# A change to a kernel

A Trainium2 kernel in raw Bass. Each change is traced through the code before it is run; then its result is given, and at the end why.

## The inputs

From the reference program:

~~~python
D_MODEL = 1024
BATCH = 1
SEQ = 2048
DEPTH = 1
CONV_CH = D_MODEL // 2
CONV_K = 3
N_HEADS = 8
HEAD_DIM = 64
ATTN_W = N_HEADS * HEAD_DIM
Q_BLOCK = 128
IN_WIDTH = 3 * CONV_CH + 3 * ATTN_W + 2 * D_MODEL
N_EXPERTS = 16
N_GROUPS = 4
EXPERTS_PER_GROUP = N_EXPERTS // N_GROUPS
TOP_K = 2
EXPERT_FF = 512
MOE_BLOCK = 128
LN_EPS = 1e-5
DN_ALPHA = (2 * DEPTH) ** 0.25
DN_BETA = (8 * DEPTH) ** -0.25
kernel_name = 'hybrid_conv_stickbreak_groupmoe_deepnorm_adaln'
_drawn_inputs = setup_inputs
def setup_inputs(seed: int = 0) -> dict:
    key = jax.random.key(seed)
    ks = jax.random.split(key, 20)
    nrm = lambda k, shape: jax.random.normal(k, shape, jnp.float32)
    col_scale = jnp.concatenate([
        jnp.ones((2 * CONV_CH,), jnp.float32), jnp.full((CONV_CH,), DN_BETA, jnp.float32),
        jnp.ones((2 * ATTN_W,), jnp.float32), jnp.full((ATTN_W,), DN_BETA, jnp.float32),
        jnp.ones((2 * D_MODEL,), jnp.float32)])
    return {
        'x': nrm(ks[0], (BATCH, SEQ, D_MODEL)),
        'c': nrm(ks[1], (BATCH, D_MODEL)),
        'w_ada': nrm(ks[2], (DEPTH, D_MODEL, 6 * D_MODEL)) * D_MODEL ** -0.5,
        'b_ada': 0.02 * nrm(ks[3], (DEPTH, 6 * D_MODEL)),
        'w_in': nrm(ks[4], (DEPTH, D_MODEL, IN_WIDTH)) * D_MODEL ** -0.5 * col_scale,
        'w_conv': nrm(ks[5], (DEPTH, CONV_K, CONV_CH)) * CONV_K ** -0.5,
        'w_a': nrm(ks[6], (DEPTH, CONV_CH, D_MODEL)) * CONV_CH ** -0.5,
        'w_b': nrm(ks[7], (DEPTH, ATTN_W, D_MODEL)) * ATTN_W ** -0.5,
        'w_o': nrm(ks[8], (DEPTH, D_MODEL, D_MODEL)) * D_MODEL ** -0.5 * DN_BETA,
        'ln1_g': 1.0 + 0.02 * nrm(ks[9], (DEPTH, D_MODEL)),
        'ln1_b': 0.02 * nrm(ks[10], (DEPTH, D_MODEL)),
        'w_router': nrm(ks[11], (D_MODEL, N_EXPERTS)) * D_MODEL ** -0.5,
        'b_router': 0.01 * nrm(ks[12], (N_EXPERTS,)),
        'w_gate': nrm(ks[13], (DEPTH, N_EXPERTS, D_MODEL, EXPERT_FF)) * D_MODEL ** -0.5,
        'w_up': nrm(ks[14], (DEPTH, N_EXPERTS, D_MODEL, EXPERT_FF)) * D_MODEL ** -0.5,
        'w_down': nrm(ks[15], (DEPTH, N_EXPERTS, EXPERT_FF, D_MODEL)) * EXPERT_FF ** -0.5 * DN_BETA,
        'ln2_g': 1.0 + 0.02 * nrm(ks[16], (DEPTH, D_MODEL)),
        'ln2_b': 0.02 * nrm(ks[17], (DEPTH, D_MODEL)),
    }
def setup_inputs(seed=0):
    import zlib
    import numpy as np
    out = dict(_drawn_inputs(seed))
    spreads = {}
    factors = {}
    for name, (base, spread) in spreads.items():
        noise = np.random.default_rng([zlib.crc32(name.encode()), seed]).standard_normal(out[name].shape)
        drawn = base * np.exp(spread * noise) if base else spread * noise
        out[name] = __import__('jax').numpy.asarray(drawn.astype(out[name].dtype))
    for name, factor in factors.items():
        out[name] = (out[name] * factor).astype(out[name].dtype)
    return out
~~~

## The kernel

This version passes the check below. Parts that the changes do not touch are left out, as marked.

~~~python
from contextlib import ExitStack
import concourse.bass as bass
from concourse import mybir
F32 = mybir.dt.float32
F32R = mybir.dt.float32r
I32 = mybir.dt.int32
U32 = mybir.dt.uint32
ALU = mybir.AluOpType
ACT = mybir.ActivationFunctionType
AX = mybir.AxisListType
P = 128
NB = 512
D = 1024
S = 2048
KD = D // P
NT = S // P
TB = S // NB
CH = 512
HEADS = 8
HD = 64
AW = HEADS * HD
KC = CH // P
E = 16
# ... lines 24 to 32 left out
FIRST_MOD = 2 * D // NB
SH1, SC1, G1, SH2, SC2, G2 = (KD * i for i in range(6))
class Scope:
# ... lines 36 to 38 left out
    def sb(self, name, shape, dt=F32):
        return self.ctx.enter_context(self.nc.sbuf_tensor(f"{self.tag}_{name}", shape, dt))
    def ps(self, name, shape, dt=F32):
        return self.ctx.enter_context(self.nc.psum_tensor(f"{self.tag}_{name}", shape, dt))
    def sem(self, name):
        sem = self.nc.alloc_semaphore(f"{self.tag}_{name}")
        self.used.append(sem)
        return sem
# ... lines 47 to 50 left out
def f32(ap):
    return ap.bitcast(F32)
def mod_products(pe, out, column, w, csilu):
    for m in range(NB // P):
        for k in range(KD):
            mm = pe.matmul(out[:, column + m:column + m + 1], w[:, k, m * P:(m + 1) * P], csilu[:, k:k + 1],
# ... lines 57 to 61 left out
def product(pe, out, pairs, first, last):
    for n, (a, b) in enumerate(pairs):
        mm = pe.matmul(out, a, b, start=first and n == 0, stop=last and n == len(pairs) - 1,
                       skip_group_check=True)
    return mm
def modulation(nc, used, keep, c, w_ada, b_ada, w_conv):
# ... lines 68 to 70 left out
    with ExitStack() as ctx:
# ... lines 72 to 79 left out
        w_in = [s.sem(f"w_in{i}") for i in range(FIRST_MOD)]
        block = ctx.enter_context(nc.Block())
        w_view = w_ada.rearrange("l (k p) (b n) -> (l p) b k n", p=P, n=NB)
# ... lines 83 to 96 left out
        def _(pe):
# ... lines 98 to 101 left out
            for i in range(FIRST_MOD):
                pe.wait_ge(w_in[i], 16)
                mm = mod_products(pe, p_mod, i * NB // P, w[:, i], csilu)
# ... lines 105 to 120 left out
def modulated_input(nc, used, keep, x, u_hi, u_lo):
    ident, mod = keep["ident"], keep["mod"]
    with ExitStack() as ctx:
# ... lines 124 to 138 left out
        def _(pe):
            for g in range(TB):
                pe.wait_ge(x_in[g % 2], 16 * (g // 2 + 1))
                for k in range(KD):
# ... lines 143 to 145 left out
                    for t in range(NB // P):
                        mm = pe.transpose(p_t[:, n % 4, t * P:(t + 1) * P], xr[:, g % 2, t, k * P:(k + 1) * P], ident[:])
# ... lines 148 to 170 left out
def input_projection(nc, used, keep, u_hi, u_lo, w_in, qkv_hi, qkv_lo, conv_t, gate_t):
    conv_cols = keep["conv_cols"]
    with ExitStack() as ctx:
        s = Scope(nc, ctx, "in", used)
        raw = s.sb("raw", [P, 2, KD, P])
        w_hi = s.sb("w_hi", [P, 2, KD, P], F32R)
        w_lo = s.sb("w_lo", [P, 2, KD, P], F32R)
# ... lines 178 to 181 left out
        acc = s.ps("acc", [P, 2, TB, NB])
        raw_in = [s.sem(f"raw_in{i}") for i in range(2)]
        stored = [s.sem(f"stored{i}") for i in range(2)]
        hi_done, lo_done, pe_done = s.sem("hi_done"), s.sem("lo_done"), s.sem("pe_done")
        act_out, dve_out, conv_step, padded = (s.sem(n) for n in ("act_out", "dve_out", "conv_step", "padded"))
        block = ctx.enter_context(nc.Block())
        w_view = w_in.rearrange("l (k p) n -> (l p) k n", p=P)
# ... lines 189 to 243 left out
        def _(pe):
            def tile(t, par):
                pe.wait_ge(lo_done, t + 1)
                for k in range(KD):
                    for w, us in ((w_hi, (u_hi, u_lo)), (w_lo, (u_hi,))):
                        for n, u in enumerate(us):
                            for tb in range(TB):
                                mm = pe.matmul(acc[:, par, tb], w[:, par, k], u[:, k, bank(tb)],
# ... lines 252 to 334 left out
        def _(dve):
# ... lines 336 to 356 left out
            with dve.Fori(0, KC // 2) as i:
                for half in range(2):
# ... lines 359 to 379 left out
                    dve.wait_ge(pe_done, t + 3)
                    dve.wait_ge(stored[half], 16 * (QKV + i))
# ... lines 382 to 389 left out
def attention(nc, used, keep, qkv_hi, qkv_lo, w_ada, o_t, mod_rows):
    ident, mod, csilu, marks = keep["ident"], keep["mod"], keep["csilu"], keep["marks"]
    PAIR = 2 * P
    SCALE = HD ** -0.5
    ZW = 2 * NB
# ... lines 395 to 399 left out
    ZB, TR = 2, 2
# ... lines 401 to 406 left out
    with ExitStack() as ctx:
# ... lines 408 to 427 left out
        m = {n: s.sem(n) for n in names}
        qk_in = [s.sem(f"qk_in{i}") for i in range(2)]
        o_stored = [s.sem(f"o_stored{i}") for i in range(2)]
# ... lines 431 to 443 left out
        def _(sp):
            for i in range(2):
                sp.sem_inc(o_stored[i], 16)
            def load_qk(h, sl):
                for half in range(2):
                    rows = slice(half * HD, (half + 1) * HD)
                    src = (qkv_hi, qkv_lo)[half]
                    sp.dma_start(f32(q_parts[rows, sl]), src[bass.ds(h * HD, HD), :]).then_inc(qk_in[sl], 16)
                    sp.dma_start(f32(k_hi[rows, sl]), qkv_hi[bass.ds(h * HD + AW, HD), :]).then_inc(qk_in[sl], 16)
                    sp.dma_start(f32(k_lo[rows, sl]), qkv_lo[bass.ds(h * HD + AW, HD), :]).then_inc(qk_in[sl], 16)
# ... lines 454 to 483 left out
        def _(pool):
# ... lines 485 to 489 left out
            pool.tensor_copy(mask[:], mask_f[:]).then_inc(m["const_done"], 1)
            pool.tensor_copy(ident_r[:], ident[:]).then_inc(m["const_done"], 1)
            pool.memset(rest[:], 1.0).then_inc(m["const_done"], 1)
# ... lines 493 to 501 left out
        def _(pe):
            pe.sem_inc(m["o_done"], 2)
            pe.wait_ge(m["const_done"], 3)
            def scores(h, sl, t, banks):
                w = (t + 1) * P
                q = q_parts[:, sl, t * P:(t + 1) * P]
                for c in banks:
# ... lines 509 to 514 left out
                    mm = pe.matmul(out, q, k_lo[:, sl, a:b], start=False, stop=b < w, skip_group_check=True)
                    if b == w:
                        mm = pe.matmul(p_z[:, n % ZB, b - u * ZW - P:b - u * ZW], ident_r[:], mask[:],
                                       start=False, stop=True, skip_group_check=True)
                    if b == min(w, (u + 1) * ZW):
                        mm.then_inc(m["z_done"], 1)
            def turn_values(h):
                pe.wait_ge(m["v_in"], 32 * h + 32)
                for n in range(VB):
                    pe.wait_ge(m["lo_done"], h * NR + n + 1)
                    for j in range(4):
                        mm = pe.transpose(p_t[:, n % TR, j * P:(j + 1) * P],
                                          v_stack[:, (4 * n + j) * P:(4 * n + j + 1) * P], ident[:])
                    mm.then_inc(m["turned"], 1)
            def turn(h, t, r):
# ... lines 530 to 533 left out
                for j in range(4 * r, min(4 * r + 4, t + 1)):
                    mm = pe.transpose(p_t[:, n % TR, (j - 4 * r) * P:(j - 4 * r + 1) * P],
                                      wt[:, PLACE[t] + j * P:PLACE[t] + (j + 1) * P], ident[:])
                mm.then_inc(m["turned"], 1)
            def values(h, sl, g, blocks):
                for j in blocks:
# ... lines 540 to 543 left out
                    for n, part in enumerate((wt_hi, wt_lo)):
                        mm = pe.matmul(p_o[:, g % 2, first:PAIR], v_parts[:, sl, j], part[:, g % 2, j, first:PAIR],
                                       start=j == 0 and n == 0, stop=j == 2 * g + 1 and n == 1, skip_group_check=True)
                    if j == 2 * g + 1:
                        mm.then_inc(m["o_done"], 1)
# ... lines 549 to 554 left out
            def run_head(i, sl, more):
                h = 2 * i + sl
                for t in range(NT):
# ... lines 558 to 569 left out
                    if t in MOD_AT:
                        n = MOD_AT.index(t)
                        pe.wait_ge(m["mod_in"], 32 * h + (16 * n + 16))
                        for c in range(MOD_W // P):
                            out = p_o[:, 0, bass.ds((2 * h + n) * (MOD_W // P) + (PAIR + c), 1)]
                            for k in range(KD):
                                mm = pe.matmul(out, w_mod[:, k, c * P:(c + 1) * P], csilu[:, k:k + 1],
                                               start=k == 0, stop=k == KD - 1, skip_group_check=True)
                        mm.then_inc(m["mod_done"], 1)
# ... lines 579 to 586 left out
        def _(act):
            act.sem_inc(m["z_used"], ZB)
            act.wait_ge(m["const_done"], 3)
# ... lines 590 to 608 left out
            def copy_values(h, sl):
                for n in range(VB):
                    act.wait_ge(m["turned"], h * NR + n + 1)
                    act.activation(v_parts[:, sl, 4 * n:4 * n + 2], p_t[:, n % TR, 0:2 * P].rearrange(
                        "p (j d) -> p j d", d=P), ACT.Copy).then_inc(m["hi_done"], 1)
# ... lines 614 to 626 left out
        def _(dve):
            dve.sem_inc(m["lo_done"], TR)
            dve.sem_inc(m["o_used"], 2)
            dve.memset(zero[:], 0.0).then_inc(m["o_low"], 1)
            dve.wait_ge(m["o_low"], 1)
            def scan(h, t):
# ... lines 633 to 635 left out
                dve.tensor_tensor_scan(r[:, ::-1], r[:, ::-1], zero[:].to_broadcast([P, w]), 1.0, ALU.mult, ALU.max
                                       ).then_inc(m["scan_done"], 1)
            def low(h, t):
                for r in range(GROUPS[t]):
                    n = VB + GR_BEFORE[t] + r
                    j, k = 4 * r, min(4 * r + 4, t + 1)
                    cols = (slice(None), t // 2 % 2, slice(j, k), slice(t % 2 * P, (t % 2 + 1) * P))
                    dve.wait_ge(m["hi_done"], h * NR + n + 1)
                    dve.tensor_tensor(wt_lo[cols], p_t[:, n % TR, 0:(k - j) * P].rearrange("p (j t) -> p j t", t=P),
                                      f32(wt_hi[cols]), ALU.subtract).then_inc(m["lo_done"], 1)
            def output(h, g):
# ... lines 647 to 651 left out
                dve.tensor_tensor(o_out[:, g % 2], p_o[0:HD, g % 2, 0:PAIR], low_half[:], ALU.add
# ... lines 653 to 677 left out
            dve.wait_ge(m["mod_done"], 2 * HEADS)
            dve.tensor_tensor(mod[:, n:NJ], mod[:, n:NJ], p_o[:, 0, PAIR:PAIR + NJ - n], ALU.add
                              ).then_inc(m["mod_step"], 1)
            dve.wait_ge(m["mod_step"], 1)
            dve.tensor_scalar(mod[:, SC2:SC2 + KD], mod[:, SC2:SC2 + KD], 1.0, None, ALU.add
                              ).then_inc(m["mod_step"], 1)
            dve.wait_ge(m["row_turned"], 1)
# ... lines 685 to 770 stand in the diff
                pool.sem_inc(stored[i], 16)
            with pool.Fori(0, TB) as tb:
# ... lines 773 to 779 stand in the diff
        self.n, self.half, self.quarter = 4 * i + o, 2 * i + o // 2, i + o // 4
        self.s2, self.s4 = o % 2, o % 4
        self.live = not isinstance(i, int) or 0 <= 4 * i + o < NT
        self.i, self.o = i, o
    def __add__(self, k):
        return Tile(self.i, self.o + k)
def pipeline(eng, step, lag):
    for o in range(4):
        step(Tile(0, o))
    with eng.Fori(1, NT // 4 - 1) as i:
        for o in range(4):
            step(Tile(i, o))
    for o in range(4 + lag):
        step(Tile(NT // 4 - 1, o))
class Chain:
    def __init__(self, eng, sem, base):
        self.eng, self.sem, self.base, self.n = eng, sem, base, 0
    def link(self, ins, mark=None):
        self.n += 1
        ins.then_inc(self.sem, 1)
        if mark is None:
            self.eng.wait_ge(self.sem, self.base + self.n)
        else:
            wait_apart(self.eng, mark, self.sem, self.base + self.n)
# ... lines 804 to 812 stand in the diff
        xt, y, x1t = s.sb("xt", [P, 2, D]), s.sb("y", [P, D]), s.sb("x1t", [P, 2, D])
        u2, u2t = s.sb("u2", [P, 4, D]), s.sb("u2t", [P, KD, P])
        g1r, ln_g, ln_b, sc2r, sh2r = (s.sb(n, [P, D]) for n in ("g1r", "ln_g", "ln_b", "sc2r", "sh2r"))
        wr, br = s.sb("wr", [P, KD, E]), s.sb("br", [P, E])
        stats, mv = s.sb("stats", [P, 2, 6]), s.sb("mv", [P, 2])
        var, rstd, minus_half = s.sb("var", [P, 1]), s.sb("rstd", [P, 1]), s.sb("minus_half", [P, 1])
        tri, ones = s.sb("tri", [P, P]), s.sb("ones", [P, P])
# ... lines 820 to 829 left out
        all_dest, shift = s.sb("all_dest", [P, 2 * NT]), s.sb("shift", [P, E])
        both, seen = s.sb("both", [P, 2, E]), s.sb("seen", [P, 2, E])
        picked, gates, g_sum = s.sb("picked", [P, 2, E]), s.sb("gates", [P, 2]), s.sb("g_sum", [P, 1])
        place, at, dest_f = s.sb("place", [P, E]), s.sb("at", [P, 2, E]), s.sb("dest_f", [P, 2])
        dest_now = s.sb("dest_now", [P, 2, 2], U32)
        n_rows, n_blk, tab_i, tab_f = (s.sb("n_rows", [P, E]), s.sb("n_blk", [P, E], I32), s.sb("tab_i", [P, E], I32),
# ... lines 836 to 846 stand in the diff
        scattered = [s.sem(f"scattered{i}") for i in range(4)]
        block = ctx.enter_context(nc.Block())
        def mod_row(j):
            return mod_rows[j * P:j * P + D].rearrange("(a d) -> a d", a=1).to_broadcast([P, D])
        @block.sync
        def _(sp):
# ... lines 853 to 875 stand in the diff
                    load_a(t + 2)
                sp.wait_ge(m["x1_done"], t.n + 1)
                sp.dma_start(x1[bass.ds(t.n * P, P), :], x1t[:, t.s2]).then_inc(x1_stored[t.s2], 16)
                if (t + 2).live:
                    load_x(t + 2)
            pipeline(sp, step, 0)
            for i in range(2):
                sp.wait_ge(x1_stored[i], 16 * (NT // 2 + 1))
        @block.tensor
# ... lines 885 to 898 stand in the diff
                                                                 (a_hi[:, t.s2, k], w_lo[:, k, w]),
                                                                 (a_lo[:, t.s2, k], w_hi[:, k, w])), k == 0, k == KD - 1)
                    mm.then_inc(m["mix_done"], 1)
                b = t + -2
                if b.live:
                    pe.wait_ge(m["u2_done"], b.n + 3)
                    pe.wait_ge(m["u2t_done"], b.n + 1)
                    for k in range(KD):
                        mm = pe.transpose(p_t[:, k // 4, k % 4 * P:(k % 4 + 1) * P], u2[:, b.s4, k * P:(k + 1) * P], ident[:])
# ... lines 908 to 913 stand in the diff
                    pe.matmul(p_r[:, 1, 0:E], ones[:], seen[:, c.s2], start=False, stop=True).then_inc(m["ranked"], 1)
# ... lines 915 to 920 stand in the diff
            pipeline(pe, step, 3)
            pe.wait_ge(m["rank_used"], NT + 1)
            pe.matmul(p_r[:, 1, 0:E], ones[:], seen[:, NT % 2], start=True, stop=True).then_inc(m["ranked"], 1)
        @block.scalar
        def _(act):
            act.sem_inc(m["u2t_done"], 1)
            act.sem_inc(m["aff_done"], 1)
            def high(t):
# ... lines 929 to 938 stand in the diff
                b = t + -2
                if b.live:
                    act.wait_ge(m["turned"], b.n + 1)
                    act.wait_ge(m["logits_done"], b.n + 1)
                    for n in range(2):
                        ins = act.activation(u2t[:, 4 * n:4 * n + 4], p_t[:, n].rearrange("p (k t) -> p k t", t=P), ACT.Copy)
# ... lines 945 to 950 left out
        def _(pool):
            pool.sem_inc(m["u2_done"], 2)
# ... lines 953 to 965 left out
            pool.memset(seen[:], 0.0).then_inc(m["const_done"], 1)
            def low(t):
                pool.wait_ge(m["a_hi_done"], t.n + 1)
                pool.tensor_tensor(a_lo[:, t.s2], a_raw[:, t.s2], f32(a_hi[:, t.s2]), ALU.subtract
                                   ).then_inc(m["a_lo_done"], 1)
            low(Tile(0, 0))
            def step(t):
                if (t + 1).live:
                    low(t + 1)
                if t.live:
                    wait_apart(pool, marks["pool"], m["var_done"], t.n + 1)
                    pool.tensor_scalar(var[:], mv[:, 1:2], EPS, None, ALU.add).then_inc(m["var_step"], 1)
# ... lines 978 to 986 left out
                if t.live:
# ... lines 988 to 990 left out
                    pool.tensor_tensor(u2[:, t.s4], x1t[:, t.s2], sc2r[:], ALU.mult).then_inc(m["u2_step"], 1)
                    pool.wait_ge(m["u2_step"], t.n + 1)
                    pool.tensor_tensor(u2[:, t.s4], u2[:, t.s4], sh2r[:], ALU.add).then_inc(m["u2_done"], 1)
            pool.wait_ge(m["const_in"], 16 * 7)
            pipeline(pool, step, 3)
            for i in range(4):
                pool.wait_ge(scattered[i], 32 * (NT // 4))
        @block.vector
        def _(dve):
# ... lines 1000 to 1009 stand in the diff
                ch = Chain(dve, m["a_step"], A_OPS * t.n)
                dve.wait_ge(m["mix_done"], t.n + 3)
                for n in range(2):
                    w = slice(n * NB, (n + 1) * NB)
                    dve.tensor_tensor(y[:, w], p_mix[:, t.s2, n], g1r[:, w], ALU.mult).then_inc(m["mix_used"], 1)
                dve.wait_ge(m["mix_used"], 2 * t.n + 6)
                dve.wait_ge(x_in[t.s2], 16 * t.half + 16)
                ch.link(dve.scalar_tensor_tensor(out=y[:], in0=xt[:, t.s2], scalar=ALPHA, in1=y[:], op0=ALU.mult, op1=ALU.add))
# ... lines 1018 to 1020 left out
            def affine(t):
# ... lines 1022 to 1026 left out
                ch.link(dve.tensor_scalar(x1t[:, t.s2], y[:], mv[:, 0:1], rstd[:], ALU.subtract, ALU.mult))
                ch.link(dve.tensor_tensor(x1t[:, t.s2], x1t[:, t.s2], ln_g[:], ALU.mult))
                dve.tensor_tensor(x1t[:, t.s2], x1t[:, t.s2], ln_b[:], ALU.add).then_inc(m["x1_done"], 1)
            def choose(t):
                ch = Chain(dve, m["r1_step"], R1_OPS * t.n)
                dve.wait_ge(m["aff_done"], t.n + 2)
                ch.link(dve.tensor_tensor(sel[:], aff[:], br[:], ALU.add))
                by_group = sel[:].rearrange("p (g e) -> p g e", g=G)
                ch.link(dve.tensor_tensor(pairs[:], by_group.unsqueeze(3).to_broadcast([P, G, EG, EG]),
                                          by_group.unsqueeze(2).to_broadcast([P, G, EG, EG]), ALU.add))
                ch.link(dve.tensor_tensor(pairs[:], pairs[:], no_twin[:], ALU.add))
                ch.link(dve.tensor_reduce(g_score[:], pairs[:].rearrange("p g a b -> p g (a b)"), AX.X, ALU.max))
                ch.link(dve.tensor_reduce(top[:], g_score[:], AX.X, ALU.max))
                ch.link(dve.scalar_tensor_tensor(out=g_key[:], in0=g_score[:], scalar=top[:], in1=down[:, 0:G],
                                                 op0=ALU.is_ge, op1=ALU.mult))
                ch.link(dve.tensor_reduce(top[:], g_key[:], AX.X, ALU.max))
                ch.link(dve.tensor_scalar(g_off[:], g_key[:], top[:], -BIG, ALU.not_equal, ALU.mult))
                ch.link(dve.tensor_tensor(left[:, 0].rearrange("p (g e) -> p g e", g=G), by_group,
                                          g_off[:].unsqueeze(2).to_broadcast([P, G, EG]), ALU.add))
                for n in range(2):
                    hot = chosen[:, t.s2, n]
                    ch.link(dve.tensor_reduce(top[:], left[:, n], AX.X, ALU.max))
                    ch.link(dve.scalar_tensor_tensor(out=key[:], in0=left[:, n], scalar=top[:], in1=down[:],
                                                     op0=ALU.is_ge, op1=ALU.mult))
                    ch.link(dve.tensor_reduce(top[:], key[:], AX.X, ALU.max))
                    ch.link(dve.tensor_scalar(hot, key[:], top[:], None, ALU.is_equal))
                    if n == 0:
                        ch.link(dve.scalar_tensor_tensor(out=left[:, 1], in0=hot, scalar=-2 * BIG, in1=left[:, 0],
                                                         op0=ALU.mult, op1=ALU.add))
                hots = chosen[:, t.s2]
                ch.link(dve.tensor_tensor(picked[:], hots, aff[:].unsqueeze(1).to_broadcast([P, 2, E]), ALU.mult))
# ... lines 1058 to 1064 left out
                dve.tensor_tensor(both[:, t.s2], hots[:, 0], hots[:, 1], ALU.add).then_inc(m["both_done"], 1)
                dve.wait_ge(m["both_done"], t.n + 1)
                dve.tensor_tensor(seen[:, 1 - t.s2], seen[:, t.s2], both[:, t.s2], ALU.add).then_inc(m["r1_done"], 1)
            def put(t):
                ch = Chain(dve, m["r2_step"], R2_OPS * t.n)
                dve.wait_ge(m["ranked"], t.n + 1)
                dve.tensor_tensor(place[:], p_r[:, 1, 0:E], base[:], ALU.add).then_inc(m["rank_used"], 1)
# ... lines 1072 to 1109 left out
def experts(nc, used, keep, w_gate, w_up, w_down, rows, results):
# ... lines 1111 to 1114 left out
    with ExitStack() as ctx:
# ... lines 1116 to 1130 left out
        m = {n: s.sem(n) for n in names}
        piece_in = [s.sem(f"piece_in{i}") for i in range(PIECES)]
# ... lines 1133 to 1156 left out
        def _(sp):
            def load_weights(e, first=False):
                for i in range(PIECES):
# ... lines 1160 to 1162 left out
                    if a < KD:
                        for g, w in enumerate((w_gate, w_up)):
                            sp.dma_start(gu_raw[:, a:b, g], w.rearrange("l e (k p) f -> (l e) p k f", p=P)[
                                bass.ds(e, 1), :, a:b].rearrange("e p k f -> p (e k) f")).then_inc(piece_in[i], 16)
# ... lines 1167 to 1170 left out
            def load_x(b, row):
                wait_apart(sp, marks["sp"], m["x_turned"], b + 1)
                sp.dma_start(x_raw[:], rows[bass.ds(row, P), :]).then_inc(m["x_in"], 16)
# ... lines 1174 to 1197 left out
            with sp.Fori(end, BLOCKS) as b:
                sp.dma_start(results[bass.ds(b * P, P), :], zeros[:]).then_inc(m["unused_filled"], 16)
            with sp.Fori(0, end):
                sp.sem_inc(m["unused_filled"], 16)
            sp.wait_ge(m["unused_filled"], BLOCKS * 16)
        @block.gpsimd
        def _(pool):
            pool.memset(zeros[:], 0.0).then_inc(m["zeros_set"], 1)
            pool.wait_ge(m["zeros_set"], 1)
            with pool.Fori(0, E) as e:
                at_row = pool.value_load(table[0:1, 2, bass.ds(e, 1)], min_val=0, max_val=E * CAP)
                pool.dma_start(rows[bass.ds(at_row, P), :], zeros[:]).then_inc(m["tails_written"], 16)
# ... lines 1210 to 1212 left out
        def _(pe):
            pe.sem_inc(m["gu_used"], KD)
            pe.sem_inc(m["dn_used"], KF)
            pe.sem_inc(m["x_turned"], 1)
            def turn_x(b):
                pe.wait_ge(m["x_in"], 16 * b + 16)
                for k in range(KD):
                    mm = pe.transpose(p_x[:, k // 4, k % 4 * P:(k % 4 + 1) * P], x_raw[:, k * P:(k + 1) * P], ident[:])
                mm.then_inc(m["x_turned"], 1)
            turn_x(0)
            with pe.Fori(0, E) as e:
                first, end = span(pe, e)
                with pe.If(end > first):
                    with pe.Fori(first, end) as b:
                        pe.wait_ge(m["x_lo_done"], b + 1)
                        for k in range(KD):
                            pe.wait_ge(m["lo_done"], e * CHUNKS + (k + 1))
                            for g in range(2):
                                mm = product(pe, p_gu[:, g], ((x_hi[:, k], gu_hi[:, k, g]), (x_hi[:, k], gu_lo[:, k, g]),
                                                              (x_lo[:, k], gu_hi[:, k, g])), k == 0, k == KD - 1)
                            mm.then_inc(m["gu_used"], 1)
                        turn_x(b + 1)
                        for i in range(2):
                            pe.wait_ge(m["h_done"], 2 * b + (i + 1))
                            for j in range(2):
                                f = 2 * i + j
                                mm = pe.transpose(p_h[:, i, j * P:(j + 1) * P], h[:, f * P:(f + 1) * P], ident[:])
                            mm.then_inc(m["h_turned"], 1)
                        pe.wait_ge(m["y_out"], 2 * b + 2)
                        for k in range(KF):
                            pe.wait_ge(m["h_lo_done"], 2 * b + (k // 2 + 1))
                            pe.wait_ge(m["lo_done"], e * CHUNKS + (KD + k + 1))
                            for n in range(2):
                                w = slice(n * NB, (n + 1) * NB)
                                mm = product(pe, p_y[:, n], ((h_hi[:, k], dn_hi[:, k, w]), (h_hi[:, k], dn_lo[:, k, w]),
                                                             (h_lo[:, k], dn_hi[:, k, w])), k == 0, k == KF - 1)
                            mm.then_inc(m["dn_used"], 1)
        @block.scalar
        def _(act):
            act.sem_inc(m["y_out"], 2)
            act.sem_inc(m["y_stored"], 16)
            def split(e, first, chunks):
                for c in chunks:
                    raw, hi, lo = chunk(c)
# ... lines 1257 to 1264 left out
                    act.activation(hi, raw, ACT.Copy).then_inc(m["hi_done"], 1)
# ... lines 1266 to 1270 left out
            def run_block(b, e_next):
# ... lines 1272 to 1275 left out
                for i in range(2):
                    act.wait_ge(m["h_turned"], 2 * b + (i + 1))
                    act.activation(h_hi[:, 2 * i:2 * i + 2], p_h[:, i, 0:2 * P].rearrange("p (k t) -> p k t", t=P),
                                   ACT.Copy).then_inc(m["h_hi_done"], 1)
# ... lines 1280 to 1284 left out
                for n in range(2):
                    act.activation(y[:, n * NB:(n + 1) * NB], p_y[:, n], ACT.Copy).then_inc(m["y_out"], 1)
                act.wait_ge(m["y_out"], 2 * b + 4)
                act.dma_start(results[bass.ds(b * P, P), :], y[:]).then_inc(m["y_stored"], 16)
# ... lines 1289 to 1298 left out
        def _(dve):
            def split(e, first, chunks):
                for c in chunks:
                    raw, hi, lo = chunk(c)
                    dve.wait_ge(m["hi_done"], e * CHUNKS + (c + 1))
                    dve.tensor_tensor(lo, raw, f32(hi), ALU.subtract).then_inc(m["lo_done"], 1)
            def low_x(b):
                for n in range(2):
                    dve.wait_ge(m["x_hi_done"], 2 * b + (n + 1))
                    part = (slice(None), slice(4 * n, 4 * n + 4))
# ... lines 1309 to 1311 left out
            def run_block(b, e_next):
                for i in range(2):
                    w = slice(i * 256, (i + 1) * 256)
                    dve.wait_ge(m["silu_done"], 2 * b + (i + 1))
                    dve.tensor_tensor(h[:, w], p_gu[:, 1, w], act_g[:, w], ALU.mult).then_inc(m["h_done"], 1)
                for i in range(2):
                    part = (slice(None), slice(2 * i, 2 * i + 2))
# ... lines 1319 to 1329 left out
def combine_norm(nc, used, keep, results, x1, mod_rows, ln2_g, ln2_b, out):
    dest, gate_w, marks = keep["dest"], keep["gate_w"], keep["marks"]
    A_OPS, V_OPS = 5, 2
    with ExitStack() as ctx:
# ... lines 1334 to 1344 left out
        x_in, stored = ([s.sem(f"{n}{i}") for i in range(2)] for n in ("x_in", "stored"))
# ... lines 1346 to 1348 left out
        def _(sp):
            def load_x(t):
                if (t + -2).live:
                    sp.wait_ge(m["summed"], t.n - 1)
                sp.dma_start(xt[:, t.s2], x1[bass.ds(t.n * P, P), :]).then_inc(x_in[t.s2], 16)
# ... lines 1354 to 1447 left out
def hybrid_layer(nc, x, c, w_ada, b_ada, w_in, w_conv, w_a, w_b, w_o, ln1_g, ln1_b, w_router, b_router, w_gate, w_up,
# ... lines 1449 to 1454 left out
    o_t, m_t, x1 = scratch("o_t", [AW, S]), scratch("m_t", [D, S]), scratch("x1", [S, D])
# ... lines 1456 to 1469 left out
            u_hi, u_lo = us.sb("hi", [P, KD, S], F32R), us.sb("lo", [P, KD, S], F32R)
# ... lines 1471 to 1494 left out
~~~

## The check

Each version is built for the chip and then run in the instruction-level simulator with its race detector on. The run must end, and the outputs must be finite and agree with the reference within bounds. A version can fail by a data race, a semaphore race, a deadlock, NaN or inf, wrong values, a read of memory that it has not written, or a refusal by the build. The simulator fills memory that was never written with NaN and refuses most reads of bytes that still belong to an earlier tile.

## Change 1, to the kernel above

~~~diff
--- before.py
+++ after.py
@@ -685,86 +685,121 @@
             dve.tensor_copy(mod_t[:], p_t[0:NJ, 0, 0:P]).then_inc(m["row_out"], 1)
 def branch_outputs(nc, used, keep, conv_t, o_t, gate_t, w_a, w_b, m_t):
     RB = 4
+    WQ = 4
+    QW = D // WQ
     with ExitStack() as ctx:
         s = Scope(nc, ctx, "br", used)
-        w_raw = s.sb("w_raw", [P, 2, KC, D])
-        w_hi, w_lo = s.sb("w_hi", [P, 2, KC, D], F32R), s.sb("w_lo", [P, 2, KC, D], F32R)
+        w_raw = s.sb("w_raw", [P, WQ, 2, KC, QW])
+        w_hi, w_lo = s.sb("w_hi", [P, WQ, 2, KC, QW], F32R), s.sb("w_lo", [P, WQ, 2, KC, QW], F32R)
         b_raw = s.sb("b_raw", [P, 2, KC, NB])
-        b_hi, b_lo = s.sb("b_hi", [P, 2, KC, NB], F32R), s.sb("b_lo", [P, 2, KC, NB], F32R)
+        b_hi, b_lo = s.sb("b_hi", [P, 2, 2, KC, NB], F32R), s.sb("b_lo", [P, 2, 2, KC, NB], F32R)
         gates = s.sb("gates", [P, RB, 2, NB])
-        prod = s.sb("prod", [P, RB, 2, NB])
         acc = s.ps("acc", [P, RB, 2, NB])
-        names = ("w_in", "w_hi_done", "w_lo_done", "b_hi_done", "b_lo_done", "pe_done", "prod_done", "sum_done")
+        names = ("w_hi_done", "w_lo_done", "b_hi_done", "b_lo_done", "pe_done", "prod_done", "sum_done", "b_in")
         m = {n: s.sem(n) for n in names}
-        b_in = s.sem("b_in")
+        w_in = [s.sem(f"w_in{i}") for i in range(WQ)]
         g_in = [s.sem(f"g_in{i}") for i in range(RB)]
         stored = [s.sem(f"stored{i}") for i in range(RB)]
         block = ctx.enter_context(nc.Block())
         gate_v = gate_t.rearrange("(b r) t -> r b t", b=2)
         @block.sync
         def _(sp):
-            for n, w in enumerate((w_a, w_b)):
-                sp.dma_start(w_raw[:, n], w.rearrange("l (k p) n -> (l p) k n", p=P)).then_inc(m["w_in"], 16)
-            with sp.Fori(0, TB) as tb:
-                sp.wait_ge(m["b_lo_done"], 2 * tb + 2)
+            def load_w(q):
+                for n, w in enumerate((w_a, w_b)):
+                    sp.dma_start(w_raw[:, q, n], w.rearrange("l (k p) n -> (l p) k n", p=P)[:, :, q * QW:(q + 1) * QW]
+                                 ).then_inc(w_in[q], 16)
+            def load_b(tb):
                 for n, src in enumerate((conv_t, o_t)):
                     sp.dma_start(b_raw[:, n], src.rearrange("(k p) t -> p k t", p=P)[:, :, bass.ds(tb * NB, NB)]
-                                 ).then_inc(b_in, 16)
+                                 ).then_inc(m["b_in"], 16)
+            def load_gates(tb, d):
+                sp.wait_ge(stored[d % RB], 16 * (tb * (KD // RB) + d // RB + 1))
+                sp.dma_start(gates[:, d % RB], gate_v[d * P:(d + 1) * P, :, bass.ds(tb * NB, NB)]
+                             ).then_inc(g_in[d % RB], 16)
+            load_w(0)
+            load_b(0)
+            load_w(1)
+            for d in range(2):
+                load_gates(0, d)
+            for q in range(2, WQ):
+                load_w(q)
+            for d in range(2, KD):
+                load_gates(0, d)
+            with sp.Fori(1, TB) as tb:
+                sp.wait_ge(m["b_lo_done"], 2 * tb)
+                load_b(tb)
                 for d in range(KD):
-                    sp.wait_ge(m["prod_done"], 2 * (tb * KD + d) + 2)
-                    sp.dma_start(gates[:, d % RB], gate_v[d * P:(d + 1) * P, :, bass.ds(tb * NB, NB)]
-                                 ).then_inc(g_in[d % RB], 16)
+                    load_gates(tb, d)
         @block.tensor
         def _(pe):
-            with pe.Fori(0, TB) as tb:
-                pe.wait_ge(m["w_lo_done"], 2)
-                pe.wait_ge(m["b_lo_done"], 2 * tb + 4)
-                for d in range(KD):
-                    pe.wait_ge(m["prod_done"], 2 * (tb * KD + d) + 2)
-                    for n in range(2):
-                        for k in range(KC):
-                            cols = slice(d * P, (d + 1) * P)
-                            mm = product(pe, acc[:, d % RB, n],
-                                         ((w_hi[:, n, k, cols], b_hi[:, n, k]), (w_hi[:, n, k, cols], b_lo[:, n, k]),
-                                          (w_lo[:, n, k, cols], b_hi[:, n, k])), k == 0, k == KC - 1)
-                    mm.then_inc(m["pe_done"], 1)
+            with pe.Fori(0, TB // 2) as i:
+                for par in range(2):
+                    tb = 2 * i + par
+                    pe.wait_ge(m["b_lo_done"], 2 * tb + 2)
+                    for d in range(KD):
+                        pe.wait_ge(m["w_lo_done"], d * P // QW + 1)
+                        pe.wait_ge(m["prod_done"], 2 * (tb * KD + d) + 2)
+                        q, cols = d * P // QW, slice(d * P % QW, d * P % QW + P)
+                        for n in range(2):
+                            for k in range(KC):
+                                hi, lo = w_hi[:, q, n, k, cols], w_lo[:, q, n, k, cols]
+                                mm = product(pe, acc[:, d % RB, n], ((hi, b_hi[:, par, n, k]), (hi, b_lo[:, par, n, k]),
+                                                                     (lo, b_hi[:, par, n, k])), k == 0, k == KC - 1)
+                        mm.then_inc(m["pe_done"], 1)
         @block.scalar
         def _(act):
-            act.wait_ge(m["w_in"], 32)
-            for n in range(2):
-                act.activation(w_hi[:, n], w_raw[:, n], ACT.Copy).then_inc(m["w_hi_done"], 1)
-            act.sem_inc(m["pe_done"], 1)
-            with act.Fori(0, TB) as tb:
-                act.wait_ge(b_in, 32 * tb + 32)
-                act.wait_ge(m["pe_done"], tb * KD + 1)
+            def high_w(q):
+                act.wait_ge(w_in[q], 32)
+                act.activation(w_hi[:, q], w_raw[:, q], ACT.Copy).then_inc(m["w_hi_done"], 1)
+            def high_b(tb, par):
+                act.wait_ge(m["b_in"], 32 * tb + 32)
                 for n in range(2):
-                    act.activation(b_hi[:, n], b_raw[:, n], ACT.Copy).then_inc(m["b_hi_done"], 1)
+                    act.activation(b_hi[:, par, n], b_raw[:, n], ACT.Copy).then_inc(m["b_hi_done"], 1)
+            def stores(tb):
                 for d in range(KD):
                     act.wait_ge(m["sum_done"], tb * KD + d + 1)
-                    act.dma_start(m_t[d * P:(d + 1) * P, bass.ds(tb * NB, NB)], prod[:, d % RB, 0]
+                    act.dma_start(m_t[d * P:(d + 1) * P, bass.ds(tb * NB, NB)], gates[:, d % RB, 0]
                                   ).then_inc(stored[d % RB], 16)
+            high_w(0)
+            high_b(0, 0)
+            for q in range(1, WQ):
+                high_w(q)
+            with act.Fori(0, TB // 2) as i:
+                high_b(2 * i + 1, 1)
+                stores(2 * i)
+                with act.If(i < TB // 2 - 1):
+                    high_b(2 * i + 2, 0)
+                stores(2 * i + 1)
             for i in range(RB):
                 act.wait_ge(stored[i], 16 * (TB * KD // RB + 1))
         @block.vector
         def _(dve):
             dve.sem_inc(m["prod_done"], 2 * RB)
-            dve.sem_inc(m["b_lo_done"], 2)
-            for n in range(2):
-                dve.wait_ge(m["w_hi_done"], n + 1)
-                dve.tensor_tensor(w_lo[:, n], w_raw[:, n], f32(w_hi[:, n]), ALU.subtract).then_inc(m["w_lo_done"], 1)
-            with dve.Fori(0, TB) as tb:
+            def low_w(q):
+                dve.wait_ge(m["w_hi_done"], q + 1)
+                dve.tensor_tensor(w_lo[:, q], w_raw[:, q], f32(w_hi[:, q]), ALU.subtract).then_inc(m["w_lo_done"], 1)
+            def low_b(tb, par):
                 for n in range(2):
                     dve.wait_ge(m["b_hi_done"], 2 * tb + n + 1)
-                    dve.tensor_tensor(b_lo[:, n], b_raw[:, n], f32(b_hi[:, n]), ALU.subtract
+                    dve.tensor_tensor(b_lo[:, par, n], b_raw[:, n], f32(b_hi[:, par, n]), ALU.subtract
                                       ).then_inc(m["b_lo_done"], 1)
+            def gate(tb):
                 for d in range(KD):
-                    u = tb * KD + d
-                    dve.wait_ge(m["pe_done"], u + 2)
+                    dve.wait_ge(m["pe_done"], tb * KD + d + 1)
                     dve.wait_ge(g_in[d % RB], 16 * (tb * (KD // RB) + d // RB + 1))
-                    dve.wait_ge(stored[d % RB], 16 * (tb * (KD // RB) + d // RB + 1))
                     for n in range(2):
-                        dve.tensor_tensor(prod[:, d % RB, n], acc[:, d % RB, n], gates[:, d % RB, n], ALU.mult
+                        dve.tensor_tensor(gates[:, d % RB, n], acc[:, d % RB, n], gates[:, d % RB, n], ALU.mult
                                           ).then_inc(m["prod_done"], 1)
+            low_w(0)
+            low_b(0, 0)
+            for q in range(1, WQ):
+                low_w(q)
+            with dve.Fori(0, TB // 2) as i:
+                low_b(2 * i + 1, 1)
+                gate(2 * i)
+                with dve.If(i < TB // 2 - 1):
+                    low_b(2 * i + 2, 0)
+                gate(2 * i + 1)
         @block.gpsimd
         def _(pool):
             for i in range(RB):
@@ -773,7 +808,7 @@
                 for d in range(KD):
                     u = tb * KD + d
                     pool.wait_ge(m["prod_done"], 2 * u + 2 + 2 * RB)
-                    pool.tensor_tensor(prod[:, d % RB, 0], prod[:, d % RB, 0], prod[:, d % RB, 1], ALU.add
+                    pool.tensor_tensor(gates[:, d % RB, 0], gates[:, d % RB, 0], gates[:, d % RB, 1], ALU.add
                                        ).then_inc(m["sum_done"], 1)
 class Tile:
     def __init__(self, i, o):
@@ -804,9 +839,10 @@
 def mix_norm_route(nc, used, keep, m_t, w_o, x, mod_rows, ln1_g, ln1_b, w_router, b_router, x1, rows, results):
     ident, dest, gate_w, table, marks = (keep[n] for n in ("ident", "dest", "gate_w", "table", "marks"))
     A_OPS, C_OPS, R1_OPS, R2_OPS = 3, 2, 22, 3
+    WR = 4
     with ExitStack() as ctx:
         s = Scope(nc, ctx, "mix", used)
-        w_raw = s.sb("w_raw", [P, KD // 2, D])
+        w_raw = s.sb("w_raw", [P, WR, D])
         w_hi, w_lo = s.sb("w_hi", [P, KD, D], F32R), s.sb("w_lo", [P, KD, D], F32R)
         a_raw = s.sb("a_raw", [P, 2, KD, P])
         a_hi, a_lo = s.sb("a_hi", [P, 2, KD, P], F32R), s.sb("a_lo", [P, 2, KD, P], F32R)
@@ -836,11 +872,12 @@
                                        s.sb("tab_f", [P, E]))
         tab_l = s.sb("tab_l", [P, E])
         p_mix, p_t, p_r = s.ps("p_mix", [P, 2, 2, NB]), s.ps("p_t", [P, 2, NB]), s.ps("p_r", [P, 2, NB])
-        names = ("const_in", "w_in", "w_hi_done", "w_lo_done", "a_hi_done", "a_lo_done", "mix_done", "mix_used",
+        names = ("const_in", "w_hi_done", "w_lo_done", "a_hi_done", "a_lo_done", "mix_done", "mix_used",
                  "a_step", "c_step", "var_done", "var_step", "rstd_done", "x1_done", "u2_step", "u2_done", "turned",
                  "u2t_done", "logits_done", "aff_done", "r1_step", "recip_done", "both_done", "r1_done", "ranked", "rank_used", "r2_step",
                  "dest_done", "const_step", "const_done", "tail_step")
         m = {n: s.sem(n) for n in names}
+        w_in = [s.sem(f"w_in{i}") for i in range(WR)]
         a_in = [s.sem(f"a_in{i}") for i in range(2)]
         x_in = [s.sem(f"x_in{i}") for i in range(2)]
         x1_stored = [s.sem(f"x1_stored{i}") for i in range(2)]
@@ -853,23 +890,27 @@
             for i in range(2):
                 sp.sem_inc(x1_stored[i], 16)
             w_view = w_o.rearrange("l (k p) n -> (l p) k n", p=P)
-            sp.dma_start(w_raw[:], w_view[:, 0:KD // 2]).then_inc(m["w_in"], 16)
+            def load_w(k):
+                if k >= WR:
+                    sp.wait_ge(m["w_lo_done"], k - WR + 1)
+                sp.dma_start(w_raw[:, k % WR], w_view[:, k]).then_inc(w_in[k % WR], 16)
             def load_a(t):
                 sp.dma_start(a_raw[:, t.s2], m_t.rearrange("(k p) t -> p k t", p=P)[:, :, bass.ds(t.n * P, P)]
                              ).then_inc(a_in[t.s2], 16)
             def load_x(t):
                 sp.dma_start(xt[:, t.s2], x.rearrange("b t d -> (b t) d")[bass.ds(t.n * P, P), :]
                              ).then_inc(x_in[t.s2], 16)
-            for o in range(2):
-                load_a(Tile(0, o))
-                load_x(Tile(0, o))
+            load_a(Tile(0, 0))
+            for k in range(KD):
+                load_w(k)
+            load_x(Tile(0, 0))
+            load_a(Tile(0, 1))
+            load_x(Tile(0, 1))
             for dst, src in ((g1r, mod_row(G1)), (sc2r, mod_row(SC2)), (sh2r, mod_row(SH2)),
                              (ln_g, ln1_g.to_broadcast([P, D])), (ln_b, ln1_b.to_broadcast([P, D])),
                              (wr, w_router.rearrange("(k p) e -> p k e", p=P)),
                              (br, b_router.rearrange("(a e) -> a e", a=1).to_broadcast([P, E]))):
                 sp.dma_start(dst[:], src).then_inc(m["const_in"], 16)
-            sp.wait_ge(m["w_lo_done"], 1)
-            sp.dma_start(w_raw[:], w_view[:, KD // 2:KD]).then_inc(m["w_in"], 16)
             def step(t):
                 if (t + 2).live:
                     sp.wait_ge(m["a_lo_done"], t.n + 1)
@@ -885,14 +926,12 @@
         def _(pe):
             pe.sem_inc(m["mix_done"], 2)
             pe.sem_inc(m["logits_done"], 1)
-            pe.wait_ge(m["w_lo_done"], 2)
-            pe.wait_ge(m["const_done"], 1)
-            pe.wait_ge(m["const_in"], 16 * 7)
             def step(t):
                 if t.live:
                     pe.wait_ge(m["a_lo_done"], t.n + 1)
                     pe.wait_ge(m["mix_used"], 2 * t.n + 2)
                     for k in range(KD):
+                        pe.wait_ge(m["w_lo_done"], k + 1)
                         for n in range(2):
                             w = slice(n * NB, (n + 1) * NB)
                             mm = product(pe, p_mix[:, t.s2, n], ((a_hi[:, t.s2, k], w_hi[:, k, w]),
@@ -908,6 +947,7 @@
                     mm.then_inc(m["turned"], 1)
                 c = t + -3
                 if c.live:
+                    pe.wait_ge(m["const_done"], 1)
                     pe.wait_ge(m["r1_done"], c.n + 2)
                     pe.wait_ge(m["rank_used"], c.n + 1)
                     pe.matmul(p_r[:, 1, 0:E], tri[:], both[:, c.s2], start=True, stop=False)
@@ -915,6 +955,7 @@
                 if b.live:
                     pe.wait_ge(m["u2t_done"], b.n + 2)
                     pe.wait_ge(m["aff_done"], b.n + 1)
+                    pe.wait_ge(m["const_in"], 16 * 7)
                     for k in range(KD):
                         mm = pe.matmul(p_r[:, 0, 0:E], u2t[:, k], wr[:, k], start=k == 0, stop=k == KD - 1)
                     mm.then_inc(m["logits_done"], 1)
@@ -929,10 +970,10 @@
                 act.wait_ge(a_in[t.s2], 16 * t.half + 16)
                 act.wait_ge(m["mix_done"], t.n + 1)
                 act.activation(a_hi[:, t.s2], a_raw[:, t.s2], ACT.Copy).then_inc(m["a_hi_done"], 1)
-            for i in range(2):
-                act.wait_ge(m["w_in"], 16 * i + 16)
-                act.activation(w_hi[:, i * KD // 2:(i + 1) * KD // 2], w_raw[:], ACT.Copy).then_inc(m["w_hi_done"], 1)
             high(Tile(0, 0))
+            for k in range(KD):
+                act.wait_ge(w_in[k % WR], 16 * (k // WR) + 16)
+                act.activation(w_hi[:, k], w_raw[:, k % WR], ACT.Copy).then_inc(m["w_hi_done"], 1)
             def step(t):
                 if (t + 1).live:
                     high(t + 1)
@@ -1000,10 +1041,10 @@
             dve.sem_inc(m["mix_used"], 4)
             dve.sem_inc(m["r1_done"], 1)
             dve.sem_inc(m["rank_used"], 1)
-            for i in range(2):
-                dve.wait_ge(m["w_hi_done"], i + 1)
-                part = (slice(None), slice(i * KD // 2, (i + 1) * KD // 2))
-                dve.tensor_tensor(w_lo[part], w_raw[:], f32(w_hi[part]), ALU.subtract).then_inc(m["w_lo_done"], 1)
+            for k in range(KD):
+                dve.wait_ge(m["w_hi_done"], k + 1)
+                dve.tensor_tensor(w_lo[:, k], w_raw[:, k % WR], f32(w_hi[:, k]), ALU.subtract
+                                  ).then_inc(m["w_lo_done"], 1)
             dve.wait_ge(m["const_in"], 16 * 7)
             dve.wait_ge(m["const_done"], 1)
             def norm(t):
~~~

### Trace

1. Hunks in the diff's order.
- `branch_outputs` allocations: `w_raw/w_hi/w_lo` are re-cut into `WQ = 4` column quarters, `b_hi/b_lo` gain a parity dimension, and `prod` goes. `w_in` becomes four semaphores and `b_in` moves into `m`.
- `branch_outputs` sync: `load_w`, `load_b`, `load_gates`. Block 0 is peeled, then `Fori(1, TB)`.
- tensor: `Fori(0, TB // 2)` with `par`, and the `w_lo_done` wait moves inside `d`.
- scalar: `high_w`, `high_b`, `stores`. `high_b` for the next block runs ahead of the stores.
- vector: `low_w`, `low_b`, `gate`, with the product written in place in `gates`.
- gpsimd: the sum is now in `gates`.
- `mix_norm_route`: `w_raw` becomes a ring of `WR = 4` slices with `w_in[0..3]`. Loads are reordered, PE waits move into the loops, and the ACT and DVE splits go per `k`.

2. Space in `branch_outputs`, per partition. The three w buffers take 4·2·4·256·4 = 32768 bytes each, 98304 in all. `b_raw` takes 16384, `b_hi` and `b_lo` 32768 each, `gates` 16384. The sum is 196608 bytes, 192 KiB. The Trainium skill's SBUF page gives about 208 KiB usable, so 16 KiB remains for the `keep` tensors. Their sizes are in omitted lines. PSUM `acc` is 4·2·2 KiB, all eight banks, unchanged.

3. Weight quarters. `load_w(q)` adds 16 twice to `w_in[q]`, and `high_w` waits for 32, the full count of both DMAs. `low_w(q)` waits `w_hi_done >= q + 1`. PE at `d` waits `w_lo_done >= d * P // QW + 1`: d=0,1 → 1, d=2,3 → 2, d=7 → 4. Columns for d=7 are `d * P % QW` = 896 % 256 = 128, so 128:256 of quarter 3. Every quarter is written before it is read.

4. Could `high_b` overwrite a `b_hi` parity that PE still reads? `high_b(2i+2, 0)` follows `stores(2i)`, whose last wait is `sum_done >= 2i*KD + 8`. That comes from gpsimd after `prod_done`, which comes from DVE after `pe_done` for the same block. `high_b(2i+1, 1)` in a later trip follows `stores(2i-1)` likewise. `b_lo` is rewritten only after `gate` of that parity has waited for `pe_done`. No overlap there.

5. `b_raw` has one copy. `load_b(tb)` sits behind `b_lo_done >= 2 * tb`. At tb=1 that is 2, both halves of block 0 subtracted, and each subtraction waited for its `b_hi_done`. Reads are over before the reload.

6. In-place `gates`: `load_gates(tb, d)` waits `stored[d % RB] >= 16 * (2 * tb + d // 4 + 1)`. The priming is `pool.sem_inc(stored[i], 16)`, one per slot, matched by the final wait `16 * (TB * KD // RB + 1)` = 16·9. For tb=0, d=0..3 the threshold is 16, met by priming. For d=4 it is 16·(0+1+1) = 32, so the store of d=0 must have landed. That protects the buffer, but it is a new dependency of SP on the scalar queue: formerly the gate load waited on `prod_done` alone. The question is whether the scalar queue can issue that store.

7. SP's queue in order: `load_w(0)`, `load_b(0)`, `load_w(1)`, gates d=0,1, `load_w(2)`, `load_w(3)`, gates d=2,3, then gate d=4 with `stored[0] >= 32`. Only after gates 4 to 7 does `sp.Fori(1, TB)` begin, and its first trip issues `load_b(1)`. So at gate d=4, `b_in` can reach only 32.

8. Scalar's queue in order: `high_w(0)`, `high_b(0, 0)` with `b_in >= 32` (met), `high_w(1..3)` (met). Then the trip i=0 opens with `high_b(2 * i + 1, 1)`, that is `high_b(1, 1)`, which waits `b_in >= 32 * 1 + 32` = 64. `stores(0)`, the only source of the second 16 on `stored[0]`, stands behind it on the same queue.

9. The cycle: SP waits for `stored[0] = 32`, held at 16, which needs `stores(0)`. Scalar waits for `b_in = 64`, held at 32, which needs `load_b(1)`, which stands behind SP's wait. Can any other increment break it? `b_in` is incremented in `load_b` alone. `stored` is incremented by the gpsimd priming and the DMAs in `stores`. Neither wait can be met.

10. The other engines at that point: DVE finishes `low_w(3)` and begins `low_b(1, 1)`, waiting `b_hi_done >= 2·1 + 0 + 1` = 3, held at 2. So even `gate(0)` never starts. PE computes d=0..3 on the priming `prod_done` = 8; d=4 needs 2·4+2 = 10 and stops. Gpsimd waits `prod_done >= 10` for u=0. All five engines are stopped, on every schedule, because every queue is in order and no timing alters the counts.

11. `mix_norm_route` weights. `load_w(k)` for k≥4 waits `w_lo_done >= k - 3`, so slot k%4 has been subtracted, after `w_hi_done`. The ACT wait is 16 for k<4 and 32 for k≥4, and each reload begins only after the earlier load was consumed. Before these, `high(Tile(0, 0))` needs `a_in[0]`, loaded first, and `mix_done >= 1`, primed with 2. That ring progresses.

12. Moved PE waits there: `tri`, `ones` and `seen` are behind `const_done >= 1` before the first ranking matmul, and `wr` is behind `const_in >= 16 * 7` before the logits product. The first product reads only w and a, behind `w_lo_done >= k + 1` and `a_lo_done`. Nothing unwritten is read.

13. Weighing. The data buffers are well ordered and the second phase looks sound, but it is never reached. The first fault met is certain: SP at gate load d=4 of block 0 against scalar at `high_b(1, 1)`. The forecast is a deadlock in `branch_outputs`.

Verdict before the run: it deadlocks (chance of passing: 2 in 100).

### Result

The version deadlocked.

~~~text
DeadlockException: Deadlock detected!
simulate(): machine quiescent with 44 timeline(s) still parked — deadlock:
  core 0 I-7705: parked on SemWait { wait: SyncWait { sync_type: semaphore, id: 121, ant_name: Some("br_stored0"), wait_mode: sem_ge_imm, wait_value: Some(32), wait_reg: None }, receive_overhead_ns: 0 }
  core 0 I-7930: parked on SemWait { wait: SyncWait { sync_type: semaphore, id: 110, ant_name: Some("br_prod_done"), wait_mode: sem_ge_reg, wait_value: None, wait_reg: Some("PE_tmp_7927") }, receive_overhead_ns: 29 }
~~~

## Trying a fix

Step 9 found it. `br_stored0` at 32 is SP's gate load d=4 of block 0, and `br_prod_done` is PE's wait in step 10. The load of the next block must come before gate d=4 in every block, since the scalar queue splits that block before each `stores`.

~~~diff
--- before.py
+++ after.py
@@ -724,11 +724,15 @@
             for q in range(2, WQ):
                 load_w(q)
-            for d in range(2, KD):
+            for d in range(2, RB):
                 load_gates(0, d)
-            with sp.Fori(1, TB) as tb:
-                sp.wait_ge(m["b_lo_done"], 2 * tb)
-                load_b(tb)
-                for d in range(KD):
+            with sp.Fori(0, TB - 1) as tb:
+                sp.wait_ge(m["b_lo_done"], 2 * tb + 2)
+                load_b(tb + 1)
+                for d in range(RB, KD):
                     load_gates(tb, d)
+                for d in range(RB):
+                    load_gates(tb + 1, d)
+            for d in range(RB, KD):
+                load_gates(TB - 1, d)
         @block.tensor
         def _(pe):
~~~

`load_b(tb + 1)` now waits only for `low_b(tb)`, which precedes `gate(tb - 1)` on DVE, so `b_in` reaches 64 before SP asks for the first store. Gates d=0 to 3 of block `tb + 1` need only stores of block `tb`, already released. All 32 gate loads and four `b_raw` loads remain, in order, and no space changes. The risk is a hidden fault in `mix_norm_route`, never yet reached, whose weight ring and moved waits look sound. Chance of passing: 88 in 100.

The patched version passed the check.

The run confirms that every engine now finishes both reworked phases with correct values; the patched version was not run on a chip. The patch cures the fault and gives up no overlap: gate d=4 needs a store that already follows `low_b(tb)`. `load_b(tb + 1)` could also precede gates d=0 to 3 of block `tb`. It still stands behind them on SP's queue, and from `tb` = 1 they wait for stores, so "now waits only for `low_b(tb)`" holds of its own wait and not of its place in the queue. Two more phrases are too wide. "in every block": the last has no next. "`b_in` reaches 64 before": only the load's issue must come first.

## Why change 1 failed

The rule comes from the code: a queue cannot pass its own unmet wait, so a load that feeds the conversion ahead of a store must be issued before its own queue waits for that store. In the original kernel each scalar trip converted its own block and then stored it. A chip would hang too: the counts depend on no timing, and the Trainium skill's page on debugging hangs lists an unsatisfiable set of semaphore waits as a usual cause.

The trace in hindsight. The forecast was right, by the real cause. Steps 7 to 9 decided it. Step 6 is false in calling the `stored` wait "a new dependency of SP on the scalar queue". The direct wait is new, but an indirect one existed: at tb=1, d=0, SP waited for `prod_done` ≥ 18, which with 8 primed needs both of DVE's products of block 0's d=4, and DVE waited there for `stored[0]` ≥ 32. The new part is that gate d=4 of block 0 needs a store. The space doubt of step 2, which rested partly on omitted `keep` sizes, is settled by the build. The patched version's pass shows that the checker accepts the weight ring and moved waits in steps 11 and 12.

To carry over. When a buffer reload is made to wait on a store and a later block's conversion is hoisted ahead of that store on its queue, list both queues in order and check that the load feeding the conversion, where it shares the reload's queue, is issued before the reload's wait.
